# A change to a kernel

A Trainium2 kernel in Tile for eight cores. Each change is traced through the code before it is run; then its result is given, and at the end why.

## The inputs

From the reference program:

~~~python
D_MODEL = 2048
BATCH = 1
SEQ = 1024
DEPTH = 1
CHUNK = 64
EPS = 1e-6
S5_WIDTH = D_MODEL // 2
S5_GROUP = 16
S5_GROUPS = S5_WIDTH // S5_GROUP
S5_STATE = 64
S5_DT_MIN = 1e-3
S5_DT_MAX = 1e-1
RET_HEADS = 8
RET_WIDTH = D_MODEL // 2
RET_V_HEAD = RET_WIDTH // RET_HEADS
RET_QK_HEAD = RET_V_HEAD // 2
RET_QK = RET_HEADS * RET_QK_HEAD
ROPE_BASE = 10000.0
COL_SIZES = (S5_WIDTH, S5_WIDTH, RET_QK, RET_QK, RET_WIDTH, RET_WIDTH, D_MODEL, D_MODEL)
IN_COLS = 2 * S5_WIDTH + 2 * RET_QK + 2 * RET_WIDTH + 2 * D_MODEL
SPLIT_IDX = (S5_WIDTH,
             2 * S5_WIDTH,
             2 * S5_WIDTH + RET_QK,
             2 * S5_WIDTH + 2 * RET_QK,
             2 * S5_WIDTH + 2 * RET_QK + RET_WIDTH,
             2 * S5_WIDTH + 2 * RET_QK + 2 * RET_WIDTH,
             2 * S5_WIDTH + 2 * RET_QK + 2 * RET_WIDTH + D_MODEL)
kernel_name = "hybrid_s5_retention_gated_block"
_drawn_inputs = setup_float32
def setup_float32(seed: int = 0) -> dict:
    key = jax.random.key(0)
    ks = jax.random.split(key, 20)
    f32 = jnp.float32
    nrm = lambda k, s: jax.random.normal(k, s, f32)
    x = nrm(ks[0], (BATCH, SEQ, D_MODEL))
    norm_pre = 1.0 + 0.01 * nrm(ks[1], (DEPTH, D_MODEL))
    w_in = nrm(ks[2], (DEPTH, D_MODEL, IN_COLS)) * D_MODEL ** -0.5
    lam_re = -0.5 + 0.01 * nrm(ks[3], (DEPTH, S5_GROUPS, S5_STATE))
    lam_im = (math.pi * jnp.arange(S5_STATE, dtype=f32))[None, None, :] + 0.01 * nrm(ks[4], (DEPTH, S5_GROUPS, S5_STATE))
    log_step = jax.random.uniform(ks[5], (DEPTH, S5_GROUPS), f32, math.log(S5_DT_MIN), math.log(S5_DT_MAX))
    s5_b_re = nrm(ks[6], (DEPTH, S5_GROUPS, S5_STATE, S5_GROUP)) * (2 * S5_GROUP) ** -0.5
    s5_b_im = nrm(ks[7], (DEPTH, S5_GROUPS, S5_STATE, S5_GROUP)) * (2 * S5_GROUP) ** -0.5
    s5_c_re = nrm(ks[8], (DEPTH, S5_GROUPS, S5_GROUP, S5_STATE)) * (2 * S5_STATE) ** -0.5
    s5_c_im = nrm(ks[9], (DEPTH, S5_GROUPS, S5_GROUP, S5_STATE)) * (2 * S5_STATE) ** -0.5
    s5_d = nrm(ks[10], (DEPTH, S5_WIDTH))
    w_glu = nrm(ks[11], (DEPTH, S5_WIDTH, S5_WIDTH)) * S5_WIDTH ** -0.5
    b_glu = 0.01 * nrm(ks[12], (DEPTH, S5_WIDTH))
    w_proj_s5 = nrm(ks[13], (DEPTH, S5_WIDTH, D_MODEL)) * S5_WIDTH ** -0.5
    w_proj_ret = nrm(ks[14], (DEPTH, RET_WIDTH, D_MODEL)) * RET_WIDTH ** -0.5
    w_out = nrm(ks[15], (DEPTH, D_MODEL, D_MODEL)) * D_MODEL ** -0.5
    norm_post = 1.0 + 0.01 * nrm(ks[16], (DEPTH, D_MODEL))
    return {"x": x, "norm_pre": norm_pre, "w_in": w_in, "lam_re": lam_re, "lam_im": lam_im,
            "log_step": log_step, "s5_b_re": s5_b_re, "s5_b_im": s5_b_im, "s5_c_re": s5_c_re,
            "s5_c_im": s5_c_im, "s5_d": s5_d, "w_glu": w_glu, "b_glu": b_glu,
            "w_proj_s5": w_proj_s5, "w_proj_ret": w_proj_ret, "w_out": w_out, "norm_post": norm_post}
def setup_float32(seed=0):
    import zlib
    import numpy as np
    out = dict(_drawn_inputs(seed))
    spreads = {}
    factors = {'norm_pre': 10.707,
     'lam_re': 64.0,
     'lam_im': 17.397,
     'log_step': 18.164,
     's5_b_re': 34.561,
     's5_b_im': 33.483,
     's5_c_re': 34.828,
     's5_c_im': 35.524,
     'b_glu': 28.37,
     'norm_post': 46.858}
    for name, (base, spread) in spreads.items():
        noise = np.random.default_rng([zlib.crc32(name.encode()), seed]).standard_normal(out[name].shape)
        drawn = base * np.exp(spread * noise) if base else spread * noise
        out[name] = __import__('jax').numpy.asarray(drawn.astype(out[name].dtype))
    for name, factor in factors.items():
        out[name] = (out[name] * factor).astype(out[name].dtype)
    return out
def setup_inputs():
    return {k: jnp.asarray(v).astype(jnp.bfloat16) for k, v in setup_float32(0).items()}
~~~

## The kernel

This version passes the check below. Parts that the changes do not touch are left out, as marked.

~~~python
import math
import numpy as np
import ml_dtypes
import concourse.bass as bass
from concourse import mybir
from concourse.libnrt import CoreAddress, get_dma_mask_from_physical
from concourse.replica_groups import logical_to_physical_core_id
BF = mybir.dt.bfloat16
F32 = mybir.dt.float32
AF = mybir.ActivationFunctionType
OP = mybir.AluOpType
AX = mybir.AxisListType
G8 = [list(range(8))]
CORES = ("core_a", "core_b", "hbm")
EPS = 1e-6
MAGIC = 12582912.0
TWO_PI = 2.0 * math.pi
C1 = 6.28125
C2 = float(np.float32(TWO_PI - 6.28125))
C3 = float(TWO_PI - 6.28125 - C2)
INV2PI = 1.0 / TWO_PI
KV = list(range(9)) + list(range(7, -1, -1))
NK = len(KV)
def input_shard_spec():
    return {
        "lam_re": (None, CORES, None),
        "lam_im": (None, CORES, None),
        "log_step": (None, CORES),
        "s5_b_re": (None, CORES, None, None),
        "s5_b_im": (None, CORES, None, None),
        "s5_c_re": (None, CORES, None, None),
        "s5_c_im": (None, CORES, None, None),
        "s5_d": (None, CORES),
        "w_glu": (None, None, CORES),
        "b_glu": (None, CORES),
        "w_proj_s5": (None, None, CORES),
        "w_proj_ret": (None, None, CORES),
        "w_out": (None, None, CORES),
        "norm_post": (None, CORES),
    }
def _consts():
    p = np.arange(128)
    cb = np.zeros((128, 2432), np.float32)
    cb[:, 0:128] = np.eye(128)
    perm = np.zeros((128, 128))
    for base in (0, 64):
        for d in range(32):
            perm[base + d + 32, base + d] = -1.0
            perm[base + d, base + d + 32] = 1.0
    cb[:, 128:256] = perm
    cb[:, 256:384] = 1.0 / 128.0
    inv = 10000.0 ** (-np.arange(0, 64, 2, dtype=np.float64) / 64)
    ang = inv[(p % 32)][:, None] * np.arange(1024)[None, :]
    sc = np.where(p < 64, 1.0, 0.125)[:, None]
    cb[:, 384:1408] = np.cos(ang) * sc
    cb[:, 1408:2432] = np.sin(ang) * sc
    g = np.log1p(-np.exp2(-5.0 - np.arange(8)))
    i = np.arange(128)
    hb = np.zeros((8, 128, 256), np.float32)
    same = (i[:, None] // 64) == (i[None, :] // 64)
    dist = np.abs(i[:, None] - i[None, :])
    keep = same | (i[:, None] < i[None, :])
    for h in range(8):
        hb[h, :, 0:128] = np.where(keep, np.exp(dist * g[h]), 0.0)
        hb[h, :, 128:256] = np.exp((i + 1.0) * g[h])[None, :]
    hf = np.zeros((8, 128, 2), np.float32)
    for h in range(8):
        hf[h, :, 0] = np.exp((127.0 - i) * g[h])
        hf[h, :, 1] = np.exp(128.0 * g[h])
    cf = np.zeros((128, 4 + NK + 128), np.float32)
    cf[:, 0] = np.where(p < 64, math.pi / 2, 0.0)
    cf[:, 1] = np.where(p < 64, 0.0, -math.pi / 2)
    cf[:, 2] = np.where(p < 64, 1.0, -1.0)
    cf[:, 3] = EPS
    cf[:, 4:4 + NK] = np.array(KV)[None, :]
    cf[:, 4 + NK:] = np.arange(128)[None, :]
    bf = ml_dtypes.bfloat16
    return cb.astype(bf), hb.astype(bf), hf, cf
def kernel(tc, ins, outs):
    nc = tc.nc
    out = outs[0]
    cb_np, hb_np, hf_np, cf_np = _consts()
    cb_d = nc.inline_tensor(cb_np, name="cst_common")
    hb_d = nc.inline_tensor(hb_np, name="cst_head_b")
    hf_d = nc.inline_tensor(hf_np, name="cst_head_f")
    cf_d = nc.inline_tensor(cf_np, name="cst_f")
    sy, sc, ve, gp, te = nc.sync, nc.scalar, nc.vector, nc.gpsimd, nc.tensor
    with tc.sbuf_pool(name="sb", bufs=1) as sb, tc.psum_pool(name="ps", bufs=8) as pp:
        cnt = [0]
        TAGS = dict(
            w4=(5, "w_u w_qk w_v w_zs w_zr w_glu w_ps w_pr w_o0 w_o1"),
            w8=(4, "w_gs w_gr g_all0 g_all1 m_all0 m_all1"),
            hT=(4, "hT0 hT1 hT2 hT3 m_all2 m_all3 fa_c fa_d"),
            s4=(7, "bb x_my h_my hT_my ta tb argc kc ct_t st_t vv vt wv ort st trig x_res fa0 fa1 fa2 fa3"),
            s2=(8, "kth kzz kph kphr ktmp snk mt junk2 bba uT qk u2 gT zs_s zr_s qs_ k0 qx pm stb osq gsig kzt cw sw"),
            s1=(3, "c_s m0 m1 m2 m3 m4"),
            s1b=(4, "gm f0 f1 f2 f3 f4 ft jk"),
            pz=(5, "qj p_w pj_w kt zr yr ys"),
        )
        tag_of = {n: (t, b) for t, (b, ns) in TAGS.items() for n in ns.split()}
        def S(shape, dt, name):
            cnt[0] += 1
            if name in tag_of:
                t, b = tag_of[name]
                return sb.tile(shape, dt, name="%s_%d" % (name, cnt[0]), tag=t, bufs=b)
            return sb.tile(shape, dt, name=name)
        def bank(dt=F32):
            cnt[0] += 1
            return pp.tile([128, 512] if dt == F32 else [128, 1024], dt, name="b%d" % cnt[0], tag="bank")
        def after(inst, prev):
            tc.add_manual_dep(inst.ins, prev.ins.name, mybir.DependencyInfo(mybir.DependencyClass.Sync, mybir.DependencyReason.DATA), reason="load order")
            return inst
        with tc.manual_schedule(engines={mybir.EngineType.PE, mybir.EngineType.Activation, mybir.EngineType.DVE, mybir.EngineType.SP, mybir.EngineType.Pool}):
            pid = sy.partition_id()
            x_my = S([128, 2048], BF, "x_my")
            for n in range(2):
                sy.dma_start(out=x_my[:, n * 1024:(n + 1) * 1024], in_=ins["x"][0, bass.ds(pid * 128, 128), n * 1024:(n + 1) * 1024])
            warm = S([128, 2], F32, "warm")
            ve.memset(warm[:], 1.0)
            sc.activation(out=warm[:, 1:2], in_=warm[:, 0:1], func=AF.Sqrt)
            cb = S([128, 384], BF, "cb")
            sy.dma_start(out=cb[:], in_=cb_d[:, 0:384])
            ident, perm, ones = cb[:, 0:128], cb[:, 128:256], cb[:, 256:384]
            npre = S([16, 128], BF, "npre")
            sy.dma_start(out=npre[:], in_=ins["norm_pre"][0].rearrange("(k p) -> k p", p=128))
            cf = S([128, 4 + NK + 128], F32, "cf")
            sy.dma_start(out=cf[:], in_=cf_d[:])
            lamn = S([8, 4, 64], BF, "lamn")
            lsb = S([128, 8], BF, "lsb")
            sc.dma_start(out=lamn[:, 0, :], in_=ins["lam_re"][0])
            sc.dma_start(out=lamn[:, 2, :], in_=ins["lam_im"][0])
            sc.dma_start(out=lsb[:], in_=ins["log_step"][0:1, :].broadcast_to([128, 8]))
            cn = S([128, 4, 64], BF, "cn")
            sc.dma_start(out=cn[:, 0, :], in_=ins["s5_c_re"][0].rearrange("g h p -> (g h) p"))
            sc.dma_start(out=cn[:, 2, :], in_=ins["s5_c_im"][0].rearrange("g h p -> (g h) p"))
            w = ins["w_in"][0].rearrange("(k p) c -> p k c", p=128)
            w_u = S([128, 16, 128], BF, "w_u")
            w_qk = S([128, 16, 128], BF, "w_qk")
            w_v = S([128, 16, 128], BF, "w_v")
            def load_a(k0_, k1_, dep=None):
                ks = slice(k0_, k1_)
                for t, c, off, width in ((w_u, 0, 0, 128), (w_qk, 0, 2048, 64), (w_qk, 64, 2560, 64), (w_v, 0, 3072, 128)):
                    d = sy.dma_start(out=t[:, ks, c:c + width], in_=w[:, ks, bass.ds(pid * width + off, width)])
                    if dep is not None:
                        after(d, dep)
            load_a(0, 4)
            load_a(4, 8)
            bre = S([128, 8, 16], BF, "bre")
            bim = S([128, 8, 16], BF, "bim")
            for t, nm in ((bre, "s5_b_re"), (bim, "s5_b_im")):
                for hf_ in (0, 64):
                    sy.dma_start(out=t[hf_:hf_ + 64], in_=ins[nm][0].rearrange("g p h -> p g h"))
            def wcols(name, off, width, dep=None):
                t = S([128, 16, width], BF, name)
                d = sy.dma_start(out=t[:], in_=w[:, :, bass.ds(pid * width + off, width)])
                if dep is not None:
                    after(d, dep)
                return t
            eps = cf[:, 3:4]
            junk2 = S([128, 1024], BF, "junk2")
            junk = S([128, 1024], BF, "junk2")
            ssq = S([128, 4], F32, "ssq")
            for n in range(2):
                c0 = n * 1024
                sc.activation(out=junk[:, n * 512:(n + 1) * 512], in_=x_my[:, c0:c0 + 512], func=AF.Square, accum_out=ssq[:, n:n + 1])
                ve.scalar_tensor_tensor(out=junk2[:, n * 512:(n + 1) * 512], in0=x_my[:, c0 + 512:c0 + 1024], scalar=1.0, in1=x_my[:, c0 + 512:c0 + 1024],
                                        op0=OP.mult, op1=OP.mult, accum_out=ssq[:, 2 + n:3 + n])
            npT = bank(BF)
            te.transpose(out=npT[:, 0:16], in_=npre[:], identity=ident[0:16, 0:16])
            rst = S([128, 3], F32, "rst")
            ve.tensor_reduce(out=rst[:, 0:1], in_=ssq[:], axis=AX.X, op=OP.add)
            gpre = S([128, 16], F32, "gpre")
            ve.tensor_copy(out=gpre[:], in_=npT[:, 0:16])
            sc.activation(out=rst[:, 1:2], in_=rst[:, 0:1], func=AF.Sqrt, bias=eps, scale=1.0 / 2048)
            ve.reciprocal(out=rst[:, 2:3], in_=rst[:, 1:2])
            h_my = S([128, 2048], BF, "h_my")
# ... lines 177 to 182 left out
            PIECES = ((0, 2), (2, 4), (4, 8), (8, 12), (12, 16))
            NP = len(PIECES)
            def scale_h(eng, c0, c1):
                if eng is sc:
                    sc.activation(out=h_my[:, c0:c1], in_=x_my[:, c0:c1], func=AF.Copy, scale=rst[:, 2:3])
                else:
                    ve.tensor_scalar(out=h_my[:, c0:c1], in0=x_my[:, c0:c1], scalar1=rst[:, 2:3], scalar2=None, op0=OP.mult)
            scale_h(ve, 0, 512)
            scale_h(sc, 1024, 1536)
            scale_h(ve, 512, 1024)
            scale_h(sc, 1536, 2048)
            cc_cm = tc.collective(replica_groups=G8, shared_outs=[t[:] for t in hTq + g_all + yr_all + ys_all], sems=NP + 7)
            cc = cc_cm.__enter__()
            evac = []
            tb_ = []
            for (k0_, k1_) in PIECES:
                nk = k1_ - k0_
                pb = bank(BF)
                for k in range(k0_, k1_):
                    te.transpose(out=pb[:, (k - k0_) * 128:(k - k0_ + 1) * 128], in_=h_my[:, k * 128:(k + 1) * 128], identity=ident)
# ... lines 203 to 206 left out
                for k in range(k0_, k1_):
                    inc += cc.remote_dma_broadcast_einops(
                        hk(k).rearrange("p (r t) -> p r t", r=8), hT_my[:, k, :],
                        remote_sem=cc.sems[len(evac) - 1], repeat="R p f -> S p R f",
                        local_sem=cc.sems[NP + 6])
                tb_.append(inc)
            for i, (k0_, k1_) in enumerate(PIECES):
                cc.wait_inc(cc.sems[i], tb_[i], acquire=[hTq[k0_ // 4][:, k0_ % 4:(k0_ % 4) + k1_ - k0_, :]])
            load_a(8, 12, evac[4])
            load_a(12, 16, evac[4])
            def gather(slot, dst, src):
                i = cc.remote_dma_broadcast_einops(dst, src, remote_sem=cc.sems[NP + slot], repeat="R p f -> S p R f")
                cc.wait_inc(cc.sems[NP + slot], i, acquire=[dst])
            w_zs = wcols("w_zs", 1024, 128, evac[4])
            dsk = S([16, 128], BF, "dsk")
# ... lines 222 to 224 left out
            hb = S([128, 256], BF, "hb")
            hf = S([128, 2], F32, "hf")
            sy.dma_start(out=hb[:], in_=hb_d[bass.ds(pid, 1)].rearrange("o p c -> (o p) c"))
            sy.dma_start(out=hf[:], in_=hf_d[bass.ds(pid, 1)].rearrange("o p c -> (o p) c"))
            dmask, xi = hb[:, 0:128], hb[:, 128:256]
            zeta, g128 = hf[:, 0:1], hf[:, 1:2]
            trig = S([128, 2048], BF, "trig")
            sy.dma_start(out=trig[:], in_=cb_d[:, 384:2432])
            cos_t, sin_t = trig[:, 0:1024], trig[:, 1024:2048]
            w_zr = wcols("w_zr", 4096, 128)
            w_gs = wcols("w_gs", 5120, 256)
            w_gr = wcols("w_gr", 7168, 256)
            kt = S([128, 8, 128], BF, "kt")
            gp.memset(kt[:], 0.0)
            ub = [bank(), bank()]
            qb = [bank(), bank()]
            vb = [bank(), bank()]
            def group_a(k):
                for j in range(8):
                    te.matmul(ub[j // 4][:, (j % 4) * 128:(j % 4 + 1) * 128],
                              lhsT=hk(k).rearrange("p (c j) -> p c j", j=8)[:, :, j], rhs=w_u[:, k, :],
                              start=(k == 0 and j % 4 == 0), stop=(k == 15), skip_group_check=True)
                for n in range(2):
                    te.matmul(qb[n][:], lhsT=w_qk[:, k, :], rhs=hk(k)[:, n * 512:(n + 1) * 512], start=(k == 0), stop=(k == 15))
                for t in range(8):
                    te.matmul(vb[t // 4][:, (t % 4) * 128:(t % 4 + 1) * 128],
                              lhsT=hk(k)[:, t * 128:(t + 1) * 128], rhs=w_v[:, k, :],
                              start=(k == 0 and t % 4 == 0), stop=(k == 15), skip_group_check=True)
            ve.tensor_copy(out=lamn[:].rearrange("g (a b) p -> g a b p", b=2)[:, :, 1, :], in_=lamn[:].rearrange("g (a b) p -> g a b p", b=2)[:, :, 0, :])
            ve.tensor_copy(out=cn[:].rearrange("g (a b) p -> g a b p", b=2)[:, :, 1, :], in_=cn[:].rearrange("g (a b) p -> g a b p", b=2)[:, :, 0, :])
            lamT = bank(BF)
            te.transpose(out=lamT[:, 0:8], in_=lamn[:, 0:2, :].rearrange("g i p -> g (i p)"), identity=ident[0:8, 0:8])
            te.transpose(out=lamT[:, 8:16], in_=lamn[:, 2:4, :].rearrange("g i p -> g (i p)"), identity=ident[0:8, 0:8])
            cT = bank(BF)
            te.transpose(out=cT[:, 0:128], in_=cn[:, 0:2, :].rearrange("g i p -> g (i p)"), identity=ident)
            te.transpose(out=cT[:, 128:256], in_=cn[:, 2:4, :].rearrange("g i p -> g (i p)"), identity=ident)
            for k in range(16):
                group_a(k)
            c_s = S([128, 2, 8, 16], F32, "c_s")
            ve.tensor_scalar(out=c_s[:].rearrange("p a g h -> p (a g h)"), in0=cT[:, 0:256], scalar1=cf[:, 2:3], scalar2=None, op0=OP.mult)
            lam = S([128, 16], F32, "lam")
            ve.tensor_copy(out=lam[:], in_=lamT[:, 0:16])
            lr, li = lam[:, 0:8], lam[:, 8:16]
            sm = S([128, 24, 8], F32, "sm")
            smn = [0]
            def small():
                smn[0] += 1
                return sm[:, smn[0] - 1, :]
# ... lines 273 to 276 left out
            ve.tensor_tensor(out=ang, in0=li, in1=step, op=OP.mult)
            def reduce_angle(dst, src, tmp, terms, eng=ve):
                eng.tensor_scalar(out=tmp, in0=src, scalar1=INV2PI, scalar2=MAGIC, op0=OP.mult, op1=OP.add)
                ve.tensor_scalar(out=tmp, in0=tmp, scalar1=-MAGIC, scalar2=None, op0=OP.add)
                cur = src
                for c in terms:
                    ve.scalar_tensor_tensor(out=dst, in0=tmp, scalar=-c, in1=cur, op0=OP.mult, op1=OP.add)
                    cur = dst
                ve.tensor_scalar(out=dst, in0=dst, scalar1=3.1415925, scalar2=-3.1415925, op0=OP.min, op1=OP.max)
# ... lines 286 to 289 left out
            reduce_angle(th8, t8s, small(), (C1, C2))
            argc = S([128, 1024], F32, "argc")
            kc = S([128, 1024], F32, "kc")
            ct_t = S([128, 8, 128], F32, "ct_t")
            st_t = S([128, 8, 128], F32, "st_t")
            gp.tensor_tensor(out=argc[:].rearrange("p (g c) -> p g c", g=8), in0=th8.unsqueeze(2).broadcast_to([128, 8, 128]),
                             in1=cf[:, 4 + NK:].unsqueeze(1).broadcast_to([128, 8, 128]), op=OP.mult)
            gp.tensor_scalar(out=kc[:], in0=argc[:], scalar1=INV2PI, scalar2=MAGIC, op0=OP.mult, op1=OP.add)
            gp.tensor_scalar(out=kc[:], in0=kc[:], scalar1=-MAGIC, scalar2=-TWO_PI, op0=OP.add, op1=OP.mult)
            gp.tensor_tensor(out=argc[:], in0=argc[:], in1=kc[:], op=OP.add)
            f3 = lambda t: t[:].rearrange("p g c -> p (g c)")
            kv = cf[:, 4:4 + NK]
            kvb = kv.unsqueeze(1).broadcast_to([128, 8, NK])
# ... lines 303 to 317 left out
            sn, sh, s2 = small(), small(), small()
            sc.activation(out=sn, in_=th, func=AF.Sin)
            sc.activation(out=sh, in_=th, func=AF.Sin, scale=0.5)
            snk = S([128, 2, 8, NK], F32, "snk")
            sc.activation(out=snk[:], in_=kphr[:], func=AF.Sin)
            r8 = mag[:, :, 8]
            sc.activation(out=f3(st_t), in_=argc[:], func=AF.Sin, scale=1.0 - 1e-5)
            sc.activation(out=kc[:], in_=argc[:], func=AF.Sin, scale=0.5)
            e_t = S([128, 2, 8, NK], F32, "e_t")
            ve.tensor_tensor(out=e_t[:], in0=snk[:], in1=mag[:].unsqueeze(1).broadcast_to([128, 2, 8, NK]), op=OP.mult)
            E1, E2 = e_t[:, 0], e_t[:, 1]
            em, om = small(), small()
            ve.tensor_scalar(out=om, in0=tn, scalar1=-1.0, scalar2=1.0, op0=OP.mult, op1=OP.add)
            ve.reciprocal(out=om, in_=om)
            ve.scalar_tensor_tensor(out=em, in0=tn, scalar=2.0, in1=om, op0=OP.mult, op1=OP.mult)
# ... lines 333 to 365 left out
            ve.tensor_copy(out=bbs[64:128], in_=bbi[64:128])
            def outer(dst, a0, e0, a1, e1, ks, nk, op):
                ta = S([128, 8, nk, 16], F32, "ta")
                tb = S([128, 8, nk, 16], F32, "tb")
                sh4 = [128, 8, nk, 16]
                ve.tensor_tensor(out=ta[:], in0=a0.unsqueeze(2).broadcast_to(sh4), in1=e0[:, :, ks:ks + nk].unsqueeze(3).broadcast_to(sh4), op=OP.mult)
                gp.tensor_tensor(out=tb[:], in0=a1.unsqueeze(2).broadcast_to(sh4), in1=e1[:, :, ks:ks + nk].unsqueeze(3).broadcast_to(sh4), op=OP.mult)
                f4 = lambda t: t[:].rearrange("p g k h -> p (g k h)")
                if op == "sub":
                    ve.tensor_tensor(out=f4(dst), in0=f4(ta), in1=f4(tb), op=OP.subtract)
                else:
                    ve.scalar_tensor_tensor(out=f4(dst), in0=f4(ta), scalar=-1.0, in1=f4(tb), op0=OP.mult, op1=OP.subtract)
            bba = S([128, 8, 8, 16], BF, "bba")
            outer(bba, bbr, E1, bbi, E2, 9, 8, "sub")
            ve.tensor_tensor(out=kc[:], in0=kc[:], in1=kc[:], op=OP.mult)
            ve.tensor_scalar(out=f3(ct_t), in0=kc[:], scalar1=-2.0, scalar2=1.0, op0=OP.mult, op1=OP.add)
            cab = S([128, 8, 9, 16], BF, "cab")
            outer(cab, c_s[:, 0], E1, c_s[:, 1], E2, 0, 9, "sub")
            qj = S([128, 8, 8, 16], BF, "qj")
            outer(qj, c_s[:, 0], E2, c_s[:, 1], E1, 1, 8, "negadd")
            def evac_a():
                uT = S([128, 8, 8, 16], BF, "uT")
                for n in range(2):
                    sc.copy(out=uT[:, :, n * 4:(n + 1) * 4, :].rearrange("p g j h -> p j g h"),
                            in_=ub[n][:].rearrange("p (j g h) -> p j g h", j=4, g=8))
                qk = S([128, 1024], BF, "qk")
                v_sb = S([128, 8, 128], BF, "v_sb")
                for n in range(2):
                    ve.tensor_copy(out=qk[:, n * 512:(n + 1) * 512], in_=qb[n][:])
                    sc.copy(out=v_sb[:, n * 4:(n + 1) * 4, :].rearrange("p t e -> p (t e)"), in_=vb[n][:])
                return uT, qk, v_sb
            uT, qk, v_sb = evac_a()
            def proj_unit(wt, c0, n):
                b = bank()
                for k in range(16):
                    te.matmul(b[:], lhsT=wt[:, k, c0:c0 + 128], rhs=hk(k)[:, n * 512:(n + 1) * 512], start=(k == 0), stop=(k == 15))
                return b
# ... lines 403 to 405 left out
            zrg = S([128, 1024], BF, "zr_s")
            def silu_unit(wt, t, sg_, n):
                b = proj_unit(wt, 0, n)
                r = slice(n * 512, (n + 1) * 512)
                sc.activation(out=sg_[:, r], in_=b[:], func=AF.Sigmoid)
                ve.tensor_tensor(out=t[:, r], in0=b[:], in1=sg_[:, r], op=OP.mult)
            sg = S([128, 2, 2, 1024], BF, "sg")
            def gate_unit(M, a, n):
                b = proj_unit((w_gs, w_gr)[a], M * 128, n)
                sc.activation(out=sg[:, M, a, n * 512:(n + 1) * 512], in_=b[:], func=AF.Sigmoid)
# ... lines 416 to 530 left out
            for n in range(2):
                ob = bank()
                for t4 in range(4):
# ... lines 534 to 536 left out
                    if t:
                        te.matmul(o, lhsT=stb[:, t, :], rhs=qx[:, t, :], start=False, stop=True, skip_group_check=True)
                obs.append(ob)
            gb = bank(BF)
            gate_b = proj_unit(w_gs, 0, 0)
            for t in range(8):
                te.transpose(out=gb[:, t * 128:(t + 1) * 128], in_=gT[:, t].rearrange("p g h -> p (g h)"), identity=ident)
            cc.wait_inc(cc.sems[NP + 6], 16 * gp.remote_dma_broadcast_local_sem_inc, acquire_for_writing=[hT_my[:]], block_collective=True)
            g_my = S([128, 1024], BF, "g_my")
            for n in range(2):
                ve.tensor_copy(out=g_my[:, n * 512:(n + 1) * 512].rearrange("p (c t) -> p t c", t=8),
                               in_=gb[:].rearrange("p (t c) -> p t c", t=8)[:, :, n * 64:(n + 1) * 64])
                gather(n, g_all[n][:], g_my[:, n * 512:(n + 1) * 512])
            for n in range(2):
                sc.activation(out=osq[:, n * 512:(n + 1) * 512], in_=obs[n][:], func=AF.Square)
# ... lines 552 to 564 left out
            w_glu = S([128, 8, 128], BF, "w_glu")
            sy.dma_start(out=w_glu[:], in_=ins["w_glu"][0].rearrange("(k p) c -> p k c", p=128))
            w_ps = S([128, 8, 256], BF, "w_ps")
            sy.dma_start(out=w_ps[:], in_=ins["w_proj_s5"][0].rearrange("(k p) c -> p k c", p=128))
            w_pr = S([128, 8, 256], BF, "w_pr")
            sy.dma_start(out=w_pr[:], in_=ins["w_proj_ret"][0].rearrange("(k p) c -> p k c", p=128))
            x_res = S([128, 8, 256], BF, "x_res")
            sy.dma_start(out=x_res[:], in_=ins["x"][0].rearrange("(t p) c -> p t c", p=128)[:, :, bass.ds(pid * 256, 256)])
            gpost = S([128, 256], BF, "gpost")
            sy.dma_start(out=gpost[:], in_=ins["norm_post"][0:1, :].broadcast_to([128, 256]))
            w_o = []
            for i in range(2):
                w_o.append(S([128, 8, 256], BF, "w_o%d" % i))
                sy.dma_start(out=w_o[i][:], in_=ins["w_out"][0].rearrange("(k p) c -> p k c", p=128)[:, i * 8:(i + 1) * 8, :])
            gate_unit(1, 0, 0)
            gate_unit(0, 1, 0)
# ... lines 581 to 592 left out
            BLK = ((0, 256), (256, 256), (512, 256), (768, 128), (896, 128))
            NB = len(BLK)
            ssa = [S([128, 8, n_ // 128], F32, "ssa%d" % b) for b, (_, n_) in enumerate(BLK)]
            def open_back(m_, f_, blks):
                nt = sum(BLK[b][1] for b in blks) // 128
                cm = tc.collective(replica_groups=G8, shared_outs=[t[:] for t in m_ + f_] + [ssa[b][:] for b in blks], sems=3 * len(blks))
                c = cm.__enter__()
                sems = iter(c.sems)
                return cm, c, sems
            def route(src_logical, dst_logical, node):
                sp = logical_to_physical_core_id(src_logical, node)
                dp = logical_to_physical_core_id(dst_logical, node)
                ca = CoreAddress.from_physical(dp)
                return ca.pnc, ca.rid, get_dma_mask_from_physical(sp, dp)
            def to_root(pairs):
                s_ = next(cc_s)
                for arm in tc.SwitchCoreId([mybir.EngineType.Pool], n=128):
                    r = arm.logical % 8
                    root = arm.logical - r
                    pnc, rid, mask = route(arm.logical, root, arm.node_id_4)
                    for dst, src in pairs:
                        cc.remote_dma(dst[:, r, :], src, remote_sem=s_, pid=pnc, routing_id=rid, dma_engine_mask=mask)
                    if r == 0:
                        total = sum(bin(route(root + q, root, arm.node_id_4)[2]).count("1") for q in range(8))
                        cc.wait_inc(s_, total * len(pairs), acquire=[d for d, _ in pairs])
            def gather2(dst, src, acq):
                s_ = next(cc_s)
                i = cc.remote_dma_broadcast_einops(dst, src, remote_sem=s_, repeat="R p f -> S p R f")
                cc.wait_inc(s_, i, acquire=[acq])
            def proj(b):
                t0_, TB = BLK[b]
                h_, q0 = t0_ // 512, t0_ % 512
                m = S([128, 2, TB], BF, "m%d" % b)
                for M in range(2):
                    mb = bank()
                    for a, (wt, y) in enumerate(((w_pr, yr_all), (w_ps, ys_all))):
                        for k in range(8):
                            te.matmul(mb[:, a * TB:(a + 1) * TB], lhsT=wt[:, k, M * 128:(M + 1) * 128], rhs=y[h_][:, k, q0:q0 + TB],
                                      start=(k == 0 and a == 0), stop=(k == 7), skip_group_check=True)
                    gm = S([128, 2, TB], BF, "gm")
                    for a in range(2):
                        ve.tensor_tensor(out=gm[:, a], in0=mb[:, a * TB:(a + 1) * TB], in1=sg[:, M, 1 - a, t0_:t0_ + TB], op=OP.mult)
                    ve.tensor_tensor(out=m[:, M, :], in0=gm[:, 0], in1=gm[:, 1], op=OP.add)
                gather2(m_all[b].rearrange("p r m t -> p r (m t)"), m[:].rearrange("p m t -> p (m t)"), m_all[b])
            def final(b):
                t0_, TB = BLK[b]
                NT = TB // 128
                ob = bank()
                ss = S([128, NT], F32, "ss%d" % b)
                for t in range(NT):
                    for k in range(16):
                        te.matmul(ob[:, t * 256:(t + 1) * 256], lhsT=m_all[b][:, k // 2, k % 2, t * 128:(t + 1) * 128], rhs=w_o[k // 8][:, k % 8, :],
                                  start=(k == 0 and t == 0), stop=(k == 15), skip_group_check=True)
                    jk = S([128, 256], BF, "jk")
                    sc.activation(out=jk[:], in_=ob[:, t * 256:(t + 1) * 256], func=AF.Square, accum_out=ss[:, t:t + 1])
                gather2(ssa[b][:], ss[:], ssa[b][:])
                return ob
            def finish(b, ob):
                t0_, TB = BLK[b]
                NT = TB // 128
                rs = S([128, 3, NT], F32, "rs%d" % b)
                ve.tensor_reduce(out=rs[:, 0, :], in_=ssa[b][:].rearrange("p r t -> p t r"), axis=AX.X, op=OP.add)
                sc.activation(out=rs[:, 1, :], in_=rs[:, 0, :], func=AF.Sqrt, bias=eps, scale=1.0 / 2048)
                ve.reciprocal(out=rs[:, 2, :], in_=rs[:, 1, :])
                pairs = []
                for t in range(NT):
                    tt = t0_ // 128 + t
                    f = S([128, 256], BF, "f%d" % b)
                    ft = S([128, 256], F32, "ft")
                    ve.scalar_tensor_tensor(out=ft[:], in0=ob[:, t * 256:(t + 1) * 256], scalar=rs[:, 2, t:t + 1], in1=gpost[:], op0=OP.mult, op1=OP.mult)
                    ve.tensor_tensor(out=f[:], in0=ft[:], in1=x_res[:, tt, :], op=OP.add)
                    pairs.append((fa[tt], f[:]))
                to_root(pairs)
                for t in range(NT):
                    tt = t0_ // 128 + t
                    sy.dma_start(out=out[0, tt * 128:(tt + 1) * 128, :].rearrange("p (r c) -> p r c", r=8), in_=fa[tt])
            m01 = [S([128, 8, 2, 256], BF, "m_all%d" % b) for b in range(2)]
            f01 = [S([128, 8, 256], BF, "fa%d" % b) for b in range(4)]
            for t in f01:
                gp.memset(t[:], 0.0)
            cc_cm, cc, cc_s = open_back(m01, f01, (0, 1))
            m_all = [t[:] for t in m01]
            fa = [t[:] for t in f01]
            proj(0)
            proj(1)
# ... lines 678 to 684 left out
            gate_unit(1, 1, 1)
            cc_cm.__exit__(None, None, None)
            m2 = S([128, 8, 2, 256], BF, "m_all2")
            m3 = S([128, 2, 8, 2, 128], BF, "m_all3")
            f2 = [S([128, 2, 8, 256], BF, "fa_%s" % i) for i in "cd"]
            for t in f2:
                ve.memset(t[:], 0.0)
            cc_cm, cc, cc_s = open_back([m2, m3], f2, (2, 3, 4))
            m_all += [m2[:], m3[:, 0], m3[:, 1]]
            fa += [f2[i // 2][:, i % 2] for i in range(4)]
            proj(2)
            proj(3)
            proj(4)
            o2 = final(2)
# ... lines 699 to 705 left out
~~~

## The check

Each version is built for the chip and then run in the instruction-level simulator with its race detector on. The run must end, and the outputs must be finite and agree with the reference within bounds. A version can fail by a data race, a semaphore race, a deadlock, NaN or inf, wrong values, a read of memory that it has not written, or a refusal by the build. The simulator fills memory that was never written with NaN and refuses most reads of bytes that still belong to an earlier tile. Tile gives a tile its slot at its first write; tiles of one tag take their slots in the order in which the code first writes them, while other ready work may be reordered; a deadlock over slots is found when the kernel is built.

## Change 1, to the kernel above

~~~diff
--- before.py
+++ after.py
@@ -23,6 +23,7 @@
 NK = len(KV)
 def input_shard_spec():
     return {
+        "x": (None, CORES, None),
         "lam_re": (None, CORES, None),
         "lam_im": (None, CORES, None),
         "log_step": (None, CORES),
@@ -75,15 +76,16 @@
     cf[:, 4:4 + NK] = np.array(KV)[None, :]
     cf[:, 4 + NK:] = np.arange(128)[None, :]
     bf = ml_dtypes.bfloat16
-    return cb.astype(bf), hb.astype(bf), hf, cf
+    cbf = np.concatenate([cb[:, 0:384].astype(bf), cf.view(bf)], axis=1)
+    return cbf, cb[:, 384:].astype(bf), hb.astype(bf), hf
 def kernel(tc, ins, outs):
     nc = tc.nc
     out = outs[0]
-    cb_np, hb_np, hf_np, cf_np = _consts()
+    cb_np, tr_np, hb_np, hf_np = _consts()
     cb_d = nc.inline_tensor(cb_np, name="cst_common")
     hb_d = nc.inline_tensor(hb_np, name="cst_head_b")
     hf_d = nc.inline_tensor(hf_np, name="cst_head_f")
-    cf_d = nc.inline_tensor(cf_np, name="cst_f")
+    tr_d = nc.inline_tensor(tr_np, name="cst_trig")
     sy, sc, ve, gp, te = nc.sync, nc.scalar, nc.vector, nc.gpsimd, nc.tensor
     with tc.sbuf_pool(name="sb", bufs=1) as sb, tc.psum_pool(name="ps", bufs=8) as pp:
         cnt = [0]
@@ -93,7 +95,7 @@
             hT=(4, "hT0 hT1 hT2 hT3 m_all2 m_all3 fa_c fa_d"),
             s4=(7, "bb x_my h_my hT_my ta tb argc kc ct_t st_t vv vt wv ort st trig x_res fa0 fa1 fa2 fa3"),
             s2=(8, "kth kzz kph kphr ktmp snk mt junk2 bba uT qk u2 gT zs_s zr_s qs_ k0 qx pm stb osq gsig kzt cw sw"),
-            s1=(3, "c_s m0 m1 m2 m3 m4"),
+            s1=(3, "wm c_s m0 m1 m2 m3 m4"),
             s1b=(4, "gm f0 f1 f2 f3 f4 ft jk"),
             pz=(5, "qj p_w pj_w kt zr yr ys"),
         )
@@ -110,29 +112,23 @@
         def after(inst, prev):
             tc.add_manual_dep(inst.ins, prev.ins.name, mybir.DependencyInfo(mybir.DependencyClass.Sync, mybir.DependencyReason.DATA), reason="load order")
             return inst
+        x_my = S([128, 2048], BF, "x_my")
+        for n in range(2):
+            sy.dma_start(out=x_my[:, n * 1024:(n + 1) * 1024], in_=ins["x"][0, :, n * 1024:(n + 1) * 1024])
+        warm = S([128, 2], F32, "warm")
+        ve.memset(warm[:], 1.0)
+        sc.activation(out=warm[:, 1:2], in_=warm[:, 0:1], func=AF.Sqrt)
+        wm = S([128, 512], BF, "wm")
+        gp.memset(wm[:], 0.0)
+        NCF = 4 + NK + 128
+        cb = S([128, 384 + 2 * NCF], BF, "cb")
+        sy.dma_start(out=cb[:], in_=cb_d[:])
+        ident, perm, ones = cb[:, 0:128], cb[:, 128:256], cb[:, 256:384]
+        cf = cb[:, 384:384 + 2 * NCF].bitcast(F32)
+        npre = S([16, 128], BF, "npre")
+        sy.dma_start(out=npre[:], in_=ins["norm_pre"][0].rearrange("(k p) -> k p", p=128))
         with tc.manual_schedule(engines={mybir.EngineType.PE, mybir.EngineType.Activation, mybir.EngineType.DVE, mybir.EngineType.SP, mybir.EngineType.Pool}):
             pid = sy.partition_id()
-            x_my = S([128, 2048], BF, "x_my")
-            for n in range(2):
-                sy.dma_start(out=x_my[:, n * 1024:(n + 1) * 1024], in_=ins["x"][0, bass.ds(pid * 128, 128), n * 1024:(n + 1) * 1024])
-            warm = S([128, 2], F32, "warm")
-            ve.memset(warm[:], 1.0)
-            sc.activation(out=warm[:, 1:2], in_=warm[:, 0:1], func=AF.Sqrt)
-            cb = S([128, 384], BF, "cb")
-            sy.dma_start(out=cb[:], in_=cb_d[:, 0:384])
-            ident, perm, ones = cb[:, 0:128], cb[:, 128:256], cb[:, 256:384]
-            npre = S([16, 128], BF, "npre")
-            sy.dma_start(out=npre[:], in_=ins["norm_pre"][0].rearrange("(k p) -> k p", p=128))
-            cf = S([128, 4 + NK + 128], F32, "cf")
-            sy.dma_start(out=cf[:], in_=cf_d[:])
-            lamn = S([8, 4, 64], BF, "lamn")
-            lsb = S([128, 8], BF, "lsb")
-            sc.dma_start(out=lamn[:, 0, :], in_=ins["lam_re"][0])
-            sc.dma_start(out=lamn[:, 2, :], in_=ins["lam_im"][0])
-            sc.dma_start(out=lsb[:], in_=ins["log_step"][0:1, :].broadcast_to([128, 8]))
-            cn = S([128, 4, 64], BF, "cn")
-            sc.dma_start(out=cn[:, 0, :], in_=ins["s5_c_re"][0].rearrange("g h p -> (g h) p"))
-            sc.dma_start(out=cn[:, 2, :], in_=ins["s5_c_im"][0].rearrange("g h p -> (g h) p"))
             w = ins["w_in"][0].rearrange("(k p) c -> p k c", p=128)
             w_u = S([128, 16, 128], BF, "w_u")
             w_qk = S([128, 16, 128], BF, "w_qk")
@@ -143,19 +139,27 @@
                     d = sy.dma_start(out=t[:, ks, c:c + width], in_=w[:, ks, bass.ds(pid * width + off, width)])
                     if dep is not None:
                         after(d, dep)
+            def wcols(name, off, width, dep=None):
+                t = S([128, 16, width], BF, name)
+                d = sy.dma_start(out=t[:], in_=w[:, :, bass.ds(pid * width + off, width)])
+                if dep is not None:
+                    after(d, dep)
+                return t
             load_a(0, 4)
+            lamn = S([8, 4, 64], BF, "lamn")
+            lsb = S([128, 8], BF, "lsb")
+            sy.dma_start(out=lamn[:, 0, :], in_=ins["lam_re"][0])
+            sy.dma_start(out=lamn[:, 2, :], in_=ins["lam_im"][0])
+            sy.dma_start(out=lsb[:], in_=ins["log_step"][0:1, :].broadcast_to([128, 8]))
+            cn = S([128, 4, 64], BF, "cn")
+            sy.dma_start(out=cn[:, 0, :], in_=ins["s5_c_re"][0].rearrange("g h p -> (g h) p"))
+            sy.dma_start(out=cn[:, 2, :], in_=ins["s5_c_im"][0].rearrange("g h p -> (g h) p"))
             load_a(4, 8)
             bre = S([128, 8, 16], BF, "bre")
             bim = S([128, 8, 16], BF, "bim")
             for t, nm in ((bre, "s5_b_re"), (bim, "s5_b_im")):
                 for hf_ in (0, 64):
                     sy.dma_start(out=t[hf_:hf_ + 64], in_=ins[nm][0].rearrange("g p h -> p g h"))
-            def wcols(name, off, width, dep=None):
-                t = S([128, 16, width], BF, name)
-                d = sy.dma_start(out=t[:], in_=w[:, :, bass.ds(pid * width + off, width)])
-                if dep is not None:
-                    after(d, dep)
-                return t
             eps = cf[:, 3:4]
             junk2 = S([128, 1024], BF, "junk2")
             junk = S([128, 1024], BF, "junk2")
@@ -165,6 +169,11 @@
                 sc.activation(out=junk[:, n * 512:(n + 1) * 512], in_=x_my[:, c0:c0 + 512], func=AF.Square, accum_out=ssq[:, n:n + 1])
                 ve.scalar_tensor_tensor(out=junk2[:, n * 512:(n + 1) * 512], in0=x_my[:, c0 + 512:c0 + 1024], scalar=1.0, in1=x_my[:, c0 + 512:c0 + 1024],
                                         op0=OP.mult, op1=OP.mult, accum_out=ssq[:, 2 + n:3 + n])
+            wb = bank()
+            def warm_pe(n):
+                for _ in range(n):
+                    te.matmul(wb[:], lhsT=wm[:, 0:128], rhs=wm[:], start=True, stop=True)
+            warm_pe(8)
             npT = bank(BF)
             te.transpose(out=npT[:, 0:16], in_=npre[:], identity=ident[0:16, 0:16])
             rst = S([128, 3], F32, "rst")
@@ -191,7 +200,8 @@
             scale_h(sc, 1024, 1536)
             scale_h(ve, 512, 1024)
             scale_h(sc, 1536, 2048)
-            cc_cm = tc.collective(replica_groups=G8, shared_outs=[t[:] for t in hTq + g_all + yr_all + ys_all], sems=NP + 7)
+            x_res = S([128, 8, 256], BF, "x_res")
+            cc_cm = tc.collective(replica_groups=G8, shared_outs=[t[:] for t in hTq + g_all + yr_all + ys_all] + [x_res[:]], sems=NP + 8)
             cc = cc_cm.__enter__()
             evac = []
             tb_ = []
@@ -229,7 +239,7 @@
             dmask, xi = hb[:, 0:128], hb[:, 128:256]
             zeta, g128 = hf[:, 0:1], hf[:, 1:2]
             trig = S([128, 2048], BF, "trig")
-            sy.dma_start(out=trig[:], in_=cb_d[:, 384:2432])
+            sy.dma_start(out=trig[:], in_=tr_d[:])
             cos_t, sin_t = trig[:, 0:1024], trig[:, 1024:2048]
             w_zr = wcols("w_zr", 4096, 128)
             w_gs = wcols("w_gs", 5120, 256)
@@ -258,6 +268,7 @@
             cT = bank(BF)
             te.transpose(out=cT[:, 0:128], in_=cn[:, 0:2, :].rearrange("g i p -> g (i p)"), identity=ident)
             te.transpose(out=cT[:, 128:256], in_=cn[:, 2:4, :].rearrange("g i p -> g (i p)"), identity=ident)
+            warm_pe(3)
             for k in range(16):
                 group_a(k)
             c_s = S([128, 2, 8, 16], F32, "c_s")
@@ -541,6 +552,8 @@
             gate_b = proj_unit(w_gs, 0, 0)
             for t in range(8):
                 te.transpose(out=gb[:, t * 128:(t + 1) * 128], in_=gT[:, t].rearrange("p g h -> p (g h)"), identity=ident)
+            i = cc.remote_dma_broadcast_einops(x_res[:], x_my[:].rearrange("p (s f) -> p s f", s=8), remote_sem=cc.sems[NP + 7], rearrange="R P S F -> S P R F")
+            cc.wait_inc(cc.sems[NP + 7], i, acquire=[x_res[:]])
             cc.wait_inc(cc.sems[NP + 6], 16 * gp.remote_dma_broadcast_local_sem_inc, acquire_for_writing=[hT_my[:]], block_collective=True)
             g_my = S([128, 1024], BF, "g_my")
             for n in range(2):
@@ -568,8 +581,6 @@
             sy.dma_start(out=w_ps[:], in_=ins["w_proj_s5"][0].rearrange("(k p) c -> p k c", p=128))
             w_pr = S([128, 8, 256], BF, "w_pr")
             sy.dma_start(out=w_pr[:], in_=ins["w_proj_ret"][0].rearrange("(k p) c -> p k c", p=128))
-            x_res = S([128, 8, 256], BF, "x_res")
-            sy.dma_start(out=x_res[:], in_=ins["x"][0].rearrange("(t p) c -> p t c", p=128)[:, :, bass.ds(pid * 256, 256)])
             gpost = S([128, 256], BF, "gpost")
             sy.dma_start(out=gpost[:], in_=ins["norm_post"][0:1, :].broadcast_to([128, 256]))
             w_o = []
@@ -604,9 +615,9 @@
                 dp = logical_to_physical_core_id(dst_logical, node)
                 ca = CoreAddress.from_physical(dp)
                 return ca.pnc, ca.rid, get_dma_mask_from_physical(sp, dp)
-            def to_root(pairs):
+            def to_root(pairs, t0_):
                 s_ = next(cc_s)
-                for arm in tc.SwitchCoreId([mybir.EngineType.Pool], n=128):
+                for arm in tc.SwitchCoreId([mybir.EngineType.Pool, mybir.EngineType.SP], n=128):
                     r = arm.logical % 8
                     root = arm.logical - r
                     pnc, rid, mask = route(arm.logical, root, arm.node_id_4)
@@ -615,6 +626,8 @@
                     if r == 0:
                         total = sum(bin(route(root + q, root, arm.node_id_4)[2]).count("1") for q in range(8))
                         cc.wait_inc(s_, total * len(pairs), acquire=[d for d, _ in pairs])
+                        for tt, (dst, _) in enumerate(pairs):
+                            sy.dma_start(out=out[0, t0_ + tt * 128:t0_ + (tt + 1) * 128, :].rearrange("p (r c) -> p r c", r=8), in_=dst)
             def gather2(dst, src, acq):
                 s_ = next(cc_s)
                 i = cc.remote_dma_broadcast_einops(dst, src, remote_sem=s_, repeat="R p f -> S p R f")
@@ -637,16 +650,16 @@
             def final(b):
                 t0_, TB = BLK[b]
                 NT = TB // 128
-                ob = bank()
+                obs_ = [bank() for _ in range(NT)]
                 ss = S([128, NT], F32, "ss%d" % b)
                 for t in range(NT):
                     for k in range(16):
-                        te.matmul(ob[:, t * 256:(t + 1) * 256], lhsT=m_all[b][:, k // 2, k % 2, t * 128:(t + 1) * 128], rhs=w_o[k // 8][:, k % 8, :],
-                                  start=(k == 0 and t == 0), stop=(k == 15), skip_group_check=True)
+                        te.matmul(obs_[t][:, 0:256], lhsT=m_all[b][:, k // 2, k % 2, t * 128:(t + 1) * 128], rhs=w_o[k // 8][:, k % 8, :],
+                                  start=(k == 0), stop=(k == 15))
                     jk = S([128, 256], BF, "jk")
-                    sc.activation(out=jk[:], in_=ob[:, t * 256:(t + 1) * 256], func=AF.Square, accum_out=ss[:, t:t + 1])
+                    sc.activation(out=jk[:], in_=obs_[t][:, 0:256], func=AF.Square, accum_out=ss[:, t:t + 1])
                 gather2(ssa[b][:], ss[:], ssa[b][:])
-                return ob
+                return obs_
             def finish(b, ob):
                 t0_, TB = BLK[b]
                 NT = TB // 128
@@ -659,17 +672,12 @@
                     tt = t0_ // 128 + t
                     f = S([128, 256], BF, "f%d" % b)
                     ft = S([128, 256], F32, "ft")
-                    ve.scalar_tensor_tensor(out=ft[:], in0=ob[:, t * 256:(t + 1) * 256], scalar=rs[:, 2, t:t + 1], in1=gpost[:], op0=OP.mult, op1=OP.mult)
+                    ve.scalar_tensor_tensor(out=ft[:], in0=ob[t][:, 0:256], scalar=rs[:, 2, t:t + 1], in1=gpost[:], op0=OP.mult, op1=OP.mult)
                     ve.tensor_tensor(out=f[:], in0=ft[:], in1=x_res[:, tt, :], op=OP.add)
                     pairs.append((fa[tt], f[:]))
-                to_root(pairs)
-                for t in range(NT):
-                    tt = t0_ // 128 + t
-                    sy.dma_start(out=out[0, tt * 128:(tt + 1) * 128, :].rearrange("p (r c) -> p r c", r=8), in_=fa[tt])
+                to_root(pairs, t0_)
             m01 = [S([128, 8, 2, 256], BF, "m_all%d" % b) for b in range(2)]
             f01 = [S([128, 8, 256], BF, "fa%d" % b) for b in range(4)]
-            for t in f01:
-                gp.memset(t[:], 0.0)
             cc_cm, cc, cc_s = open_back(m01, f01, (0, 1))
             m_all = [t[:] for t in m01]
             fa = [t[:] for t in f01]
@@ -687,11 +695,10 @@
             m2 = S([128, 8, 2, 256], BF, "m_all2")
             m3 = S([128, 2, 8, 2, 128], BF, "m_all3")
             f2 = [S([128, 2, 8, 256], BF, "fa_%s" % i) for i in "cd"]
-            for t in f2:
-                ve.memset(t[:], 0.0)
             cc_cm, cc, cc_s = open_back([m2, m3], f2, (2, 3, 4))
             m_all += [m2[:], m3[:, 0], m3[:, 1]]
             fa += [f2[i // 2][:, i % 2] for i in range(4)]
+            sc.activation(out=warm[:, 1:2], in_=warm[:, 0:1], func=AF.Sqrt)
             proj(2)
             proj(3)
             proj(4)
~~~

### Trace

1. Hunks in order.
 - `input_shard_spec`: `x` is sharded over tokens, so each core holds [1,128,2048].
 - `_consts`: `cf` is packed as bf16 pairs behind `cb[:, 0:384]`; trig becomes its own inline tensor.
 - Tags: `wm` joins `s1` (3 slots).
 - Prologue: `x_my`, `warm`, `cb` and `npre` move above `manual_schedule`; `cf` becomes a bitcast view.
 - Loads of `lamn`, `lsb` and `cn` move to the SP queue; `wcols` moves.
 - `wb` bank and `warm_pe(8)`, `warm_pe(3)` are added.
 - `x_res` (tag `s4`, 7 slots) moves to the first collective's `shared_outs`; sems go from `NP + 7` to `NP + 8`.
 - `trig` loads from `tr_d`.
 - A broadcast from `x_my` to `x_res` is added after the `gT` transposes; the old `x_res` load goes.
 - `to_root` stores `out` inside the root arm, with SP added to the switch.
 - `final` takes one bank per token tile.
 - The memsets of `f01` and `f2` go, and a Sqrt on `warm` is added.

2. Sharding and loads. 1024 / 8 = 128 rows, so `ins["x"][0, :, n*1024:(n+1)*1024]` is [128,1024]: n=0 covers columns 0 to 1023, n=1 covers 1024 to 2047. The old load selected rows `pid * 128`, which are the same rows. Does any printed line still index full `x`? The only other one, the old `x_res` load, is removed. This closes.

3. Constants. NK = 17, so NCF = 4 + 17 + 128 = 149. `cf.view(bf)` is 128 x 298 and the concatenation is 682 columns, equal to `384 + 2 * NCF`. The fp32 view starts at byte 768, a multiple of 4, which meets the alignment the Trainium skill's SBUF page asks for. Could a low half of an fp32 look like a bf16 NaN? The integers have zero low halves, pi/2 has 0x0FDB and 1e-6 has 0x37BD, so none does. `tr_np` is 2048 wide and matches `trig`. This closes.

4. `wm` and `wb`. `gp.memset(wm[:], 0.0)` fills 1 KiB in `s1` before the first matmul; GpSimd writes SBUF, which is legal. The `s1` order is `wm`, `c_s`, `m0`, then `m1` in a released slot. `wb` is [128,512] fp32, one bank, with K=128 and N=512. Do the banks suffice around `warm_pe(3)`? `wb`, `lamT` and `cT` are live there; `npT` and the five `pb` banks drain through their evacuations. After `warm_pe(3)`, `wb` has no user, and group A takes 6 banks: 6 + `lamT` + `cT` = 8. This fits exactly.

5. Semaphores. With NP = 5 there are 13 sems, indices 0 to 12. Pieces use 0 to 4, the local count uses `NP + 6` = 11, and the new transfer uses `NP + 7` = 12. No printed line shares index 12.

6. Values of the broadcast. The source is `x_my` as [p, s, f] with s=8 and f=256. `R P S F -> S P R F` puts core R's column block S at slot R on core S. `x_res[:, tt, :]` is then token tile tt, columns `pid*256` on. That equals the old load. `x_my` is only read by the squares and `scale_h`, so its bytes are still x if its slot is kept.

7. Is its slot affordable? `x_my` formerly died after `scale_h`; its last read is now the broadcast after the `gT` transposes. `x_res` formerly started near the end; it is now a shared output. When does it take a slot? Peers write into shared outputs, so they must have a place when the collective opens. `m01` shows that a tile goes into `shared_outs` with no prior write, so the opening has to place it. Thus two `s4` slots are occupied through the whole S5 setup.

8. Walk of tag `s4`, 7 slots, in printed order of first writes:
 - `x_my` 1, `h_my` 2, `x_res` 3 (opening), `hT_my` 4 (evacuation, in omitted lines, before its sends), `trig` 5 (DMA), `argc` 6, `kc` 7.
 - `st_t`, by `sc.activation(out=f3(st_t), in_=argc[:], ...)`, is eighth. `h_my` is released after the transposes, so `st_t` gets its slot.
 - `argc` is last read by `sc.activation(out=kc[:], in_=argc[:], ...)`, so one slot comes free.
 - `outer(bba, ...)` writes `ta` and then `tb`, needing two slots at once, because `f4(ta)` and `f4(tb)` meet in one subtraction.

9. Which tiles still hold slots at the first `outer`?
 - `x_my`: until the new broadcast, far below.
 - `x_res`: until `finish`.
 - `hT_my`: until `cc.wait_inc(cc.sems[NP + 6], ..., acquire_for_writing=[hT_my[:]], ...)`, just after that broadcast.
 - `trig`: the rotation of q and k needs it, and `qk` is made in `evac_a()`, after all three `outer` calls. The lines that read `cos_t` are left out.
 - `kc`: squared after this `outer`, to make `ct_t`.
 - `st_t`: written, and used later with `ct_t`.
 That is six, leaving one slot for `ta` and `tb`. `bb`, if written in the omitted lines, would be one more.

10. Could the order bend so that a holder is released first? All five engines are under `manual_schedule`, so the printed order stands on each. GpSimd must issue `tb` before the broadcast that would release `x_my`. The multiply of `kc` and the copy of `qk` on VectorE come after the subtraction that needs `tb`. So each holder's release sits behind `tb` itself, which is a cycle.

11. Same count on the version before: `hT_my`, `trig`, `kc`, `st_t`, `ta`, `tb` make 6, and 7 with `bb`. That fits 7, so the model agrees with the version that passes. The change adds two. If `x_res` took its slot only at the broadcast, the count would be 7 without `bb` and 8 with it; step 7 speaks against that late placement. An early last read of `trig` in omitted lines would also relax the count by one.

12. `to_root`. `finish` now passes `t0_`; for block 3, `t0_` = 768 and one pair, so rows 768 to 895. On the root, `wait_inc` acquires the destinations before `sy.dma_start` reads them. Other cores no longer read `fa`, so the removed memsets have no reader left. Earlier, non-root cores stored zeros to `out`, so their copies were not the result compared. This closes.

13. `final`. Each token tile has its own bank with `start=(k == 0)`, so the first matmul clears its own bank, consistent with the accumulation rule of the Trainium skill's PSUM page. `finish` reads `ob[t][:, 0:256]`. Blocks 2, 3 and 4 hold 2 + 1 + 1 = 4 banks, leaving 4. The interleaving of blocks 0 and 1 is in omitted lines. The added Sqrt reads `warm[:, 0:1]`, set by the memset.

14. Weighing. Values, constants, semaphores and banks close. The fault met first is slot demand in `s4`: two longer lifetimes put eight live tiles on seven slots at `tb`, and every release lies behind `tb`. The forecast is a slot deadlock found when the kernel is built. The remaining doubt is the omitted lines that read `trig`, and the exact moment `x_res` takes its slot.

Verdict before the run: it deadlocks (chance of passing: 27 in 100).

### Result

The version deadlocked.

~~~text
concourse.bass_interp.DeadlockException: Deadlock detected!
Tile ta_75_649 (needed by I-651, InstTensorTensor from kernel.py::382) is waiting for a slot of tag 's4' of pool 'sb' (bufs=7); all of that tag's slots are held by bb_72_638, hT_my_22_166, kc_61_586, st_t_63_588, trig_44_250, x_my_1_100, x_res_33_181.
If the tiles on a line above must be live at the same time, raise bufs= for their tag or give some of them another tag.
Core 0, ins I-652, InstTensorTensor from kernel.py::383 deadlocked waiting for instruction I-651, InstTensorTensor from kernel.py::382 to start in instruction I-652
Core 0, ins I-653, InstTensorTensor from kernel.py::386 deadlocked waiting for instruction I-651, InstTensorTensor from kernel.py::382 to complete in instruction I-653
Core 0, ins I-653, InstTensorTensor from kernel.py::386 deadlocked waiting for instruction I-652, InstTensorTensor from kernel.py::383 to complete in instruction I-653
Core 0, ins I-654, InstTensorTensor from kernel.py::391 deadlocked waiting for instruction I-653, InstTensorTensor from kernel.py::386 to start in instruction I-654
Core 0, ins I-655, InstTensorScalarPtr from kernel.py::392 deadlocked waiting for instruction I-654, InstTensorTensor from kernel.py::391 to complete in instruction I-655
Core 0, ins I-655, InstTensorScalarPtr from kernel.py::392 deadlocked waiting for instruction I-652, InstTensorTensor from kernel.py::383 to start in instruction I-655
Core 0, ins I-659, InstTensorTensor from kernel.py::382 deadlocked waiting for instruction I-655, InstTensorScalarPtr from kernel.py::392 to start in instruction I-659
Core 0, ins I-660, InstTensorTensor from kernel.py::383 deadlocked waiting for instruction I-659, InstTensorTensor from kernel.py::382 to start in instruction I-660
Core 0, ins I-660, InstTensorTensor from kernel.py::383 deadlocked waiting for instruction I-652, InstTensorTensor from kernel.py::383 to start in instruction I-660
[cut]
~~~

## Trying a fix

Steps 8 to 10 found it. At the first `outer`, `ta_75` finds all seven `s4` slots held, `x_my_1` and `x_res_33` among them; `bb_72`, which step 9 left open, is the seventh holder. With `tb` nine are needed. The repair must shorten both added lifetimes: two more slots would cost 9 KiB.

~~~diff
--- before.py
+++ after.py
@@ -201,6 +201,5 @@
             scale_h(ve, 512, 1024)
             scale_h(sc, 1536, 2048)
-            x_res = S([128, 8, 256], BF, "x_res")
-            cc_cm = tc.collective(replica_groups=G8, shared_outs=[t[:] for t in hTq + g_all + yr_all + ys_all] + [x_res[:]], sems=NP + 8)
+            cc_cm = tc.collective(replica_groups=G8, shared_outs=[t[:] for t in hTq + g_all + yr_all + ys_all], sems=NP + 7)
             cc = cc_cm.__enter__()
             evac = []
@@ -553,6 +552,4 @@
             for t in range(8):
                 te.transpose(out=gb[:, t * 128:(t + 1) * 128], in_=gT[:, t].rearrange("p g h -> p (g h)"), identity=ident)
-            i = cc.remote_dma_broadcast_einops(x_res[:], x_my[:].rearrange("p (s f) -> p s f", s=8), remote_sem=cc.sems[NP + 7], rearrange="R P S F -> S P R F")
-            cc.wait_inc(cc.sems[NP + 7], i, acquire=[x_res[:]])
             cc.wait_inc(cc.sems[NP + 6], 16 * gp.remote_dma_broadcast_local_sem_inc, acquire_for_writing=[hT_my[:]], block_collective=True)
             g_my = S([128, 1024], BF, "g_my")
@@ -582,4 +579,6 @@
             w_pr = S([128, 8, 256], BF, "w_pr")
             sy.dma_start(out=w_pr[:], in_=ins["w_proj_ret"][0].rearrange("(k p) c -> p k c", p=128))
+            x_src = S([128, 2048], BF, "x_my")
+            sy.dma_start(out=x_src[:], in_=ins["x"][0])
             gpost = S([128, 256], BF, "gpost")
             sy.dma_start(out=gpost[:], in_=ins["norm_post"][0:1, :].broadcast_to([128, 256]))
@@ -605,7 +604,7 @@
             NB = len(BLK)
             ssa = [S([128, 8, n_ // 128], F32, "ssa%d" % b) for b, (_, n_) in enumerate(BLK)]
-            def open_back(m_, f_, blks):
+            def open_back(m_, f_, blks, more=0):
                 nt = sum(BLK[b][1] for b in blks) // 128
-                cm = tc.collective(replica_groups=G8, shared_outs=[t[:] for t in m_ + f_] + [ssa[b][:] for b in blks], sems=3 * len(blks))
+                cm = tc.collective(replica_groups=G8, shared_outs=[t[:] for t in m_ + f_] + [ssa[b][:] for b in blks], sems=3 * len(blks) + more)
                 c = cm.__enter__()
                 sems = iter(c.sems)
@@ -679,5 +678,9 @@
             m01 = [S([128, 8, 2, 256], BF, "m_all%d" % b) for b in range(2)]
             f01 = [S([128, 8, 256], BF, "fa%d" % b) for b in range(4)]
-            cc_cm, cc, cc_s = open_back(m01, f01, (0, 1))
+            x_res = S([128, 8, 256], BF, "x_res")
+            cc_cm, cc, cc_s = open_back(m01, f01 + [x_res], (0, 1), 1)
+            x_sem = next(cc_s)
+            x_inc = cc.remote_dma_broadcast_einops(x_res[:], x_src[:].rearrange("p (s f) -> p s f", s=8), remote_sem=x_sem, rearrange="R P S F -> S P R F")
+            cc.wait_inc(x_sem, x_inc, acquire=[x_res[:]])
             m_all = [t[:] for t in m01]
             fa = [t[:] for t in f01]
~~~

At the first `outer` the live `s4` tiles are again `bb`, `hT_my`, `kc`, `st_t`, `trig`, `ta` and `tb`: seven. Later `x_src`, `x_res` and four `fa` tiles make six. No space is added, and the extra count has its own semaphore. The open risks are faults that the build deadlock hid: the untested rearranging broadcast, the stores inside the root arm, and bank demand in `final` with its left-out interleaving. Chance of passing: 72 in 100.

The patched version passed the check.

The run confirms that the slot demand is met; the patched version was not run on a chip. The patch cures the fault. It gives up the single load of `x`: each core loads its shard twice, and `x_res` arrives in the second collective, not the first. "The repair must shorten both added lifetimes" is too strong: releasing `hT_my` before `outer` could stand in for one of them.

## Why change 1 failed

The `TAGS` line gives tag `s4` 7 slots, and the message shows that a new tile waits until one is released. A shared output with no prior write owns its slot from the opening of its collective. Before the change five other tiles held slots at the first `outer`, so `ta` and `tb` made exactly 7. As the check says, a deadlock over slots is found when the kernel is built.

On a chip. The build stops while the instructions are being ordered, so no program exists and nothing reaches a chip.

The trace in hindsight. The forecast was right. Steps 8 to 10 decided it. Step 14 is false in "eight live tiles on seven slots at `tb`": the blocked tile is `ta`, with seven others already holding slots, and `ta` and `tb` together would need nine. Step 9's "leaving one slot for `ta` and `tb`" held only without `bb`, which it allowed for next. The result settles that `x_res` holds its slot by then and that `trig` is still held, the two doubts of steps 7, 9 and 11. The doubt on `trig` rested on left-out lines; the doubt on `x_res` was about when a shared output takes its slot. The patched version passed with the sharding, constants, root stores and `final` as the change wrote them, so the deadlock hid no second fault there.

To carry over. When a change gives a tile an earlier first use or a later last read, recount every holder of its tag at the tightest allocation, including tiles whose release waits behind that allocation on an in-order engine.
